# A change to a kernel

A Trainium2 kernel in raw Bass. Each change is traced through the code before it is run; then its result is given, and at the end why.

## The inputs

From the reference program:

~~~python
D_MODEL = 1024
BATCH = 1
SEQ = 1024
DEPTH = 1
DEC_BATCH = 8
DEC_SEQ = 1
PAST_LEN = 8192
PAGE_SIZE = 128
CHUNK = 128
A_WIDTH = D_MODEL
A_HEADS = 8
A_HEAD_DIM = A_WIDTH // A_HEADS
B_WIDTH = D_MODEL
B_GROUPS = 8
CONV_W = 3
FFN_HIDDEN = ((8 * D_MODEL // 3 + 255) // 256) * 256
EPS = 1e-6
IN_COLS = 2 * A_WIDTH + 3 * B_WIDTH + 2 * D_MODEL
SPLITS = (A_WIDTH, 2 * A_WIDTH, 2 * A_WIDTH + B_WIDTH, 2 * A_WIDTH + 2 * B_WIDTH,
          2 * A_WIDTH + 3 * B_WIDTH, 2 * A_WIDTH + 3 * B_WIDTH + D_MODEL)
kernel_name = "hybrid_sgu_shortconv_decoder_step"
_drawn_inputs = setup_inputs
def setup_inputs(seed: int = 0) -> dict:
    key = jax.random.key(seed)
    ks = jax.random.split(key, 24)
    f32 = jnp.float32
    nrm = lambda k, shape, s: (jax.random.normal(k, shape, f32) * s)
    gain = lambda k, shape: (1.0 + 0.05 * jax.random.normal(k, shape, f32))
    return {
        "x_prompt": nrm(ks[0], (BATCH, SEQ, D_MODEL), 1.0),
        "x_sample": nrm(ks[1], (DEC_BATCH, DEC_SEQ, D_MODEL), 1.0),
        "state_conv": nrm(ks[2], (DEPTH, DEC_BATCH, CONV_W - 1, B_WIDTH), 0.5),
        "mix_pre_g": gain(ks[3], (DEPTH, D_MODEL)),
        "mix_post_g": gain(ks[4], (DEPTH, D_MODEL)),
        "w_in": nrm(ks[5], (DEPTH, D_MODEL, IN_COLS), D_MODEL ** -0.5),
        "sgu_ln_g": gain(ks[6], (DEPTH, A_WIDTH)),
        "sgu_ln_b": nrm(ks[7], (DEPTH, A_WIDTH), 0.02),
        "w_s": nrm(ks[8], (DEPTH, A_HEADS, CHUNK, CHUNK), CHUNK ** -0.5),
        "b_s": 1.0 + nrm(ks[9], (DEPTH, A_HEADS, CHUNK), 0.1),
        "conv_w": nrm(ks[10], (DEPTH, CONV_W, B_WIDTH), CONV_W ** -0.5),
        "w_a_out": nrm(ks[11], (DEPTH, A_WIDTH, D_MODEL), A_WIDTH ** -0.5),
        "w_b_out": nrm(ks[12], (DEPTH, B_WIDTH, D_MODEL), B_WIDTH ** -0.5),
        "w_o": nrm(ks[13], (DEPTH, D_MODEL, D_MODEL), D_MODEL ** -0.5),
        "ffn_pre_g": gain(ks[14], (DEPTH, D_MODEL)),
        "ffn_post_g": gain(ks[15], (DEPTH, D_MODEL)),
        "w_gate": nrm(ks[16], (DEPTH, D_MODEL, FFN_HIDDEN), D_MODEL ** -0.5),
        "w_up": nrm(ks[17], (DEPTH, D_MODEL, FFN_HIDDEN), D_MODEL ** -0.5),
        "w_down": nrm(ks[18], (DEPTH, FFN_HIDDEN, D_MODEL), FFN_HIDDEN ** -0.5),
    }
def setup_inputs(seed=0):
    import zlib
    import numpy as np
    out = dict(_drawn_inputs(seed))
    spreads = {}
    factors = {'sgu_ln_b': 2.875}
    for name, (base, spread) in spreads.items():
        noise = np.random.default_rng([zlib.crc32(name.encode()), seed]).standard_normal(out[name].shape)
        drawn = base * np.exp(spread * noise) if base else spread * noise
        out[name] = __import__('jax').numpy.asarray(drawn.astype(out[name].dtype))
    for name, factor in factors.items():
        out[name] = (out[name] * factor).astype(out[name].dtype)
    return out
~~~

## The kernel

This version passes the check below. Parts that the changes do not touch are left out, as marked.

~~~python
from contextlib import ExitStack
import numpy as np
import concourse.bass as bass
from concourse import mybir
D = 1024
SEQ = 1024
NS = 8
TOK = NS + SEQ
KT = D // 128
CH = 3
CW = TOK // CH
FFN = 2816
EPS = 1e-6
PAIRS = FFN // 256
COL_U, COL_V, COL_B, COL_C, COL_X, COL_RA, COL_RB = (i * D for i in range(7))
# ... lines 16 to 18 left out
R_B = R_C + 3 * KT
R_O = R_B + 2 * KT
R_F = R_O + CH * KT
R_LOOP = R_F + 4
# ... lines 23 to 29 stand in the diff
    f32, f32r, i32 = mybir.dt.float32, mybir.dt.float32r, mybir.dt.int32
    ALU, ACT = mybir.AluOpType, mybir.ActivationFunctionType
    MUL, ADD, SUB = ALU.mult, ALU.add, ALU.subtract
    ds = bass.ds
    xt_dram = nc.dram_tensor("xt_dram", [128, KT, TOK], f32, kind="Internal").ap()
    ctx = ExitStack()
    with ctx:
        def sb(name, shape, dt=f32):
# ... lines 38 to 47 stand in the diff
        hid = op_lo
        g = sb("g", [128, KT, TOK])
        gv = g[:, :, 0:D]
        stage = [sb(f"stage{i}", [128, D]) for i in range(2)]
        ring_hi = [sb(f"ring_hi{i}", [128, D], f32r) for i in range(2)]
        ring_lo = [sb(f"ring_lo{i}", [128, D], f32r) for i in range(2)]
        tmp = [sb(f"tmp{i}", [128, TOK + 2]) for i in range(8)]
        ident = sb("ident", [128, 128])
        ones = sb("ones", [128, 128])
        par_rows = sb("par_rows", [P_ROWS, 128])
        par = sb("par", [128, P_ROWS])
        hist = sb("hist", [128, KT, 2, NS])
        ws00 = sb("ws00", [128, KT])
        mix_s = sb("mix_s", [128, KT, NS])
# ... lines 62 to 68 stand in the diff
        x_rows = [tmp[0], tmp[1]]
        x_norm, x_save, pre_gain, v_smp, ws_t, ws_rows = tmp[2:8]
        hist_rows = tmp[5]
# ... lines 72 to 77 stand in the diff
            return ap.rearrange("p (c w) -> p c w", c=CH)
        def flat2(t, m):
            return t[:, ds(m, 1), :].rearrange("p a n -> p (a n)")
        def flat3(t, m):
# ... lines 82 to 84 left out
        def tokens(t):
            return (128, NS + 128 * t) if t < 8 else (NS, 0)
# ... lines 87 to 90 left out
        pre_in, ws_in, row_in, ws00_in = sem("pre_in"), sem("ws_in"), sem("row_in"), sem("ws00_in")
# ... lines 92 to 101 left out
        w_in_done = [sem("w_loaded0"), sem("w_loaded1")]
        w_hi, pool_hi, w_lo = sem("w_hi"), sem("pool_hi"), sem("w_lo")
        acc_full = sem("acc_full")
        u_gelu, head_scaled, head_ready = sem("u_gelu"), sem("head_scaled"), sem("head_ready")
        mixed, mix_biased, u_prod = sem("mixed"), sem("mix_biased"), sem("u_prod")
        op_hi_done, op_lo_done = sem("op_hi_done"), sem("op_lo_done")
        a_sig, a_out = sem("a_sig"), sem("a_out")
        c_copied, cx_done, conv_step, h_conv, c_prod = sem("c_copied"), sem("cx_done"), sem("conv_step"), sem("h_conv"), sem("c_prod")
        tail_turned, tail_copied, tail_saved, hist_saved = sem("tail_turned"), sem("tail_copied"), sem("tail_saved"), sem("hist_saved")
        b_sig, b_out, h_sum = sem("b_sig"), sem("b_out"), sem("h_sum")
        h_hi, h_lo = sem("h_hi"), sem("h_lo")
        xt_in = sem("xt_in")
        o_copied, o_sq, o_acc = sem("o_copied"), sem("o_sq"), sem("o_acc")
# ... lines 115 to 124 stand in the diff
            def x_load(t):
                rows, _ = tokens(t)
                if t >= 2:
                    sp.wait_ge(raw_turned, t - 1)
                    sp.wait_ge(x_scaled, t - 1)
                src = x_prompt[0, 128 * t:128 * t + 128, :] if t < 8 else x_sample[:, 0, :]
                sp.dma_start(x_rows[t % 2][0:rows, 0:D], src).then_inc(x_in[t % 2], 16)
            def wv_load(k):
                sp.dma_start(gv[:, k, :], w_in[0, 128 * k:128 * k + 128, COL_V:COL_V + D]).then_inc(wv_in[k], 16)
            def load(slot, src):
                sp.dma_start(stage[slot][:, :].rearrange("p (k c) -> p k c", k=src.shape[1]), src) \
                    .then_inc(w_in_done[slot], 16)
            def columns(w, at):
                return w.rearrange("(k p) n -> p k n", p=128)[:, :, ds(at, 128)]
            def down(j, half):
                return w_down[0].rearrange("(j k p) n -> p j k n", p=128, k=2)[:, ds(j, 1), :, 512 * half:512 * half + 512] \
                    .rearrange("p a k n -> p (a k) n")
# ... lines 142 to 165 left out
            with sp.Fori(0, KT // 2) as i:
                for n in range(6):
                    at = sp.snap((COL_C, COL_X, COL_B)[n % 3] + n // 3 * 128 + i * 256)
                    sp.wait_ge(w_lo, R_C + 6 * i + n - 1)
                    load(n % 2, columns(w_in[0], at))
            with sp.Fori(1, KT + 1) as n:
# ... lines 172 to 193 stand in the diff
                    load(n % 2, columns((w_gate, w_up)[n % 2][0], at))
# ... lines 195 to 208 stand in the diff
            sp.wait_ge(xt_saved, 16 * 9)
        @block.gpsimd
        def _(pool):
            pool.memset(ident[:, :], 0.0).then_inc(consts, 1)
            pool.memset(ones[:, :], 1.0).then_inc(consts, 1)
            pool.memset(eps, EPS).then_inc(consts, 1)
            pool.wait_ge(consts, 3)
            pool.affine_select(out=ident[:, :], in_=ident[:, :], compare_op=ALU.not_equal, fill=1.0, base=0,
                               pattern=[[-1, 128]], channel_multiplier=1).then_inc(consts, 1)
            pool.wait_ge(ws_in, 16)
# ... lines 219 to 245 stand in the diff
                ins = None
                for n, (w, x) in enumerate(((w_h, x_h), (w_h, x_l), (w_l, x_h))):
                    for o, xc in zip(out, x):
                        ins = pe.matmul(o, w, xc, start=first and n == 0, stop=last and n == 2)
                return ins
            def parts(x, k, n=CH):
                return [x[:, k, CW * c:CW * c + CW] for c in range(n)]
            def unit(slot, grp, x_h, x_l):
                out = [ps[:, 3 * grp + c, 0:CW] for c in range(CH)]
                for k in range(KT):
                    w = slice(128 * k, 128 * k + 128)
                    ins = three(out, ring_hi[slot][:, w], ring_lo[slot][:, w], parts(x_h, k), parts(x_l, k), k == 0, k == KT - 1)
                ins.then_inc(acc_full, 1)
# ... lines 259 to 274 left out
            def v_tile(t):
# ... lines 276 to 280 left out
                for k in range(KT):
# ... lines 282 to 284 left out
                    ins = three(out, xn_hi[:, k, at:at + 128], xn_lo[:, k, at:at + 128], w_h, w_l, k == 0, k == KT - 1)
# ... lines 286 to 290 left out
            for t in range(9):
                v_tile(t)
                if t + 2 < 9:
                    turn(t + 2)
# ... lines 295 to 301 stand in the diff
                        pe.transpose(ps[:, 4, 128 + 16 * k:144 + 16 * k], hist_rows[0:2 * NS, 128 * k:128 * k + 128],
                                     ident[0:2 * NS, 0:2 * NS])
                    for h in range(KT):
                        ins = pe.transpose(ps[:, 6 + h // 4, 128 * (h % 4):128 * (h % 4) + 128],
                                           ws_rows[:, 128 * h:128 * h + 128], ident[:, :])
                    ins.then_inc(const_turned, 1)
# ... lines 308 to 371 left out
            def norm_sum(n, at):
                pe.matmul(ps[:, 6 + n % 2, 0:CW], ones[:, :], at, start=True, stop=True).then_inc(n_sum, 1)
            def first_norm(c):
                pe.wait_ge(o_acc, KT * (c + 1))
                norm_sum(0, tmp[3][:, 0:CW])
            def second_norm(c):
# ... lines 378 to 420 stand in the diff
                    for k in range(2):
                        w = slice(512 * k + 128 * (m % 4), 512 * k + 128 * (m % 4) + 128)
                        at = ((j - 1) % 2) * 2 + k
                        x_h, x_l = ([hid[:, ds(o + at, 1), CW * c:CW * c + CW].rearrange("p a n -> p (a n)") for c in range(CH)]
                                    for o in (0, 4))
                        ins = three([ps[:, 3 * (m % 2) + c, 0:CW] for c in range(CH)],
                                    ring_hi[slot][:, w], ring_lo[slot][:, w], x_h, x_l, k == 0, k == 1)
                    ins.then_inc(acc_full, 1)
            with nc.Fori(1, PAIRS, engines=[mybir.EngineType.PE], hint_back_edge=True) as j:
# ... lines 430 to 454 stand in the diff
                act.dma_start(hist_rows[NS * n:NS * n + NS, 0:D], state_conv[0, :, n, :]).then_inc(row_in, 16)
            act.dma_start(ws_rows[:, 0:D].rearrange("p (h j) -> p h j", h=KT), w_s[0].rearrange("h i j -> i h j")).then_inc(ws_in, 16)
            with nc.allow_non_contiguous_dma(reason="8 scalars to each partition"):
                act.dma_start(ws00[:, :], w_s[0, :, 0, 0:1].rearrange("h a -> a h").to_broadcast((128, KT))).then_inc(ws00_in, 16)
            act.dma_start(conv_sample[0, :, 0, :], state_conv[0, :, 1, :]).then_inc(hist_saved, 16)
            for counted in (a_sig, b_sig):
                act.sem_inc(counted, START)
# ... lines 462 to 510 left out
            def ring_split(s, loads):
                act.wait_ge(w_in_done[s], 16 * loads)
                act.activation(ring_hi[s][:, :], stage[s][:, :], ACT.Copy).then_inc(w_hi, 1)
# ... lines 514 to 556 left out
            def b_gate(m):
                act.wait_ge(acc_full, FREE + R_B + 2 * m + 1)
                act.wait_ge(b_out, START + m)
                act.activation(chunks(act_out[:, 0:TOK]), group(0), ACT.Sigmoid).then_inc(b_sig, 1)
            with act.Fori(0, KT - 1) as m:
                b_gate(m)
                ring_split(0, R_B // 2 + m + 2)
# ... lines 564 to 636 stand in the diff
            def link(ins):
                links[0] += 1
                ins.then_inc(chain, 1)
                dve.wait_ge(chain, links[0])
            def rsqrt(y, a, t):
                link(dve.tensor_scalar(y.bitcast(i32), a.bitcast(i32), -0.5, float(0x5F3759DF), MUL, ADD))
                for _ in range(3):
                    link(dve.tensor_tensor(t, y, y, MUL))
                    link(dve.scalar_tensor_tensor(t, t, -0.5, a, MUL, MUL))
                    link(dve.scalar_tensor_tensor(y, t, 1.5, y, ADD, MUL))
# ... lines 647 to 768 left out
            def b_combine(m):
                dve.wait_ge(acc_full, FREE + R_B + 2 * m + 2)
                dve.wait_ge(b_sig, START + m + 1)
                dve.wait_ge(h_sum, START + m)
                dve.tensor_tensor(chunks(prod[:, 0:TOK]), group(1), chunks(act_out[:, 0:TOK]), MUL).then_inc(b_out, 1)
                dve.wait_ge(b_out, START + m + 1)
                dve.tensor_tensor(flat2(g, m), flat2(g, m), prod[:, 0:TOK], ADD).then_inc(h_sum, 1)
            def h_rest(m):
                dve.wait_ge(h_hi, m + 1)
                dve.tensor_tensor(xn_lo[:, m, :], g[:, m, :], xn_hi[:, m, :].bitcast(f32), SUB).then_inc(h_lo, 1)
            dve.wait_ge(op_lo_done, START + 2 * KT)
            with dve.Fori(0, KT - 1) as m:
# ... lines 781 to 788 stand in the diff
                dve.tensor_scalar(base_t, ps[:, 6 + n, 0:CW], 1.0 / D, EPS, MUL, ADD).then_inc(n_base, 1)
                dve.wait_ge(n_sqrt, 2 * c + n + 1)
                link(dve.reciprocal(inv, root))
                link(dve.tensor_tensor(work, inv, inv, MUL))
                link(dve.scalar_tensor_tensor(work, work, -0.5, base_t, MUL, MUL))
                link(dve.scalar_tensor_tensor(inv, work, 1.5, inv, ADD, MUL))
# ... lines 795 to 845 stand in the diff
                dve.tensor_tensor(chunks(prod[:, 0:TOK]), group(1), chunks(act_out[:, 0:TOK]), MUL).then_inc(f_prod, 1)
                dve.wait_ge(f_prod, 2 * j + i + 1)
# ... lines 848 to 884 stand in the diff
         ("conv_sample", (1, NS, 2, D)), ("v_sample", (1, NS, 1, D))]
def kernel(**inputs):
    import concourse.bacc as bacc
# ... lines 888 to 899 left out
~~~

## The check

Each version is built for the chip and then run in the instruction-level simulator with its race detector on. The run must end, and the outputs must be finite and agree with the reference within bounds. A version can fail by a data race, a semaphore race, a deadlock, NaN or inf, wrong values, a read of memory that it has not written, or a refusal by the build. The simulator fills memory that was never written with NaN and refuses most reads of bytes that still belong to an earlier tile. The race detector takes semaphore waits and drains, with what follows from them, as order. Queue order serves between TensorE's matmuls and transposes, except in the row-tile case below; on another engine it does not order a compute instruction's write after an earlier compute instruction's read, whatever the distance. It also counts as data races, when nothing orders them, two engines on one PSUM bank and 32-partition quadrant, reads included; two matmuls from different row tiles of one tiling mode into one bank and quadrant; and two Pool instructions in which different Q7 cores both read or both write the same 16 partitions, the cores being counted from each operand's start partition. A wait on an engine's compute instruction covers its earlier compute instructions. Most reads of SBUF or PSUM bytes last written under another tensor's name are refused, padding included.

## Change 1, to the kernel above

~~~diff
--- before.py
+++ after.py
@@ -23,7 +23,9 @@
 R_END = R_F + 6 * PAIRS
 FREE = 9
 START = 1
-P_POST, P_PRE, P_CONV, P_ROWS = 0, KT, 2 * KT, 5 * KT
+P_POST, P_PRE, P_OUT, P_CONV, P_ROWS = 0, KT, 2 * KT, 3 * KT, 6 * KT
+O_SLOTS, O_STAGES, O_UNITS = 6, 4, CH * KT
+Y_TILES = [8, 0, 1, 2, 3, 4, 5, 6, 7]
 def build(nc, x_prompt, x_sample, state_conv, mix_pre_g, mix_post_g, w_in, sgu_ln_g, sgu_ln_b, w_s,
           b_s, conv_w, w_a_out, w_b_out, w_o, ffn_pre_g, ffn_post_g, w_gate, w_up, w_down,
           y_prompt, y_sample, conv_prompt, conv_sample, v_sample):
@@ -38,10 +40,13 @@
             return ctx.enter_context(nc.sbuf_tensor(name, shape, dt))
         def sem(name):
             return ctx.enter_context(nc.semaphore(name))
-        xn_hi = sb("xn_hi", [128, KT, TOK], f32r)
-        xn_lo = sb("xn_lo", [128, KT, TOK], f32r)
         tile_bytes = KT * TOK * 4
         op_at = (nc.sbuf_usable_end - 2 * tile_bytes) // 32 * 32
+        xn_at = op_at - 2 * tile_bytes
+        xn_hi = nc.alloc_sbuf_tensor_at("xn_hi", [128, KT, TOK], f32r, offset=xn_at)
+        xn_lo = nc.alloc_sbuf_tensor_at("xn_lo", [128, KT, TOK], f32r, offset=xn_at + tile_bytes)
+        y_sq = nc.alloc_sbuf_tensor_at("y_sq", [128, KT, TOK], f32, offset=xn_at)
+        x1_rows = nc.alloc_sbuf_tensor_at("x1_rows", [128, 8, D], f32, offset=xn_at + tile_bytes)
         op_hi = nc.alloc_sbuf_tensor_at("op_hi", [128, KT, TOK], f32r, offset=op_at)
         op_lo = nc.alloc_sbuf_tensor_at("op_lo", [128, KT, TOK], f32r, offset=op_at + tile_bytes)
         xt = nc.alloc_sbuf_tensor_at("xt", [128, KT, TOK], f32, offset=op_at)
@@ -62,7 +67,7 @@
         tail = sb("tail", [128, 2 + NS, KT])
         tail_out = sb("tail_out", [(2 + NS) * KT, 128])
         small = sb("small", [128, 64])
-        assert nc.sbuf_base <= op_at, (nc.sbuf_base, op_at)
+        assert nc.sbuf_base <= xn_at, (nc.sbuf_base, xn_at)
         eps = small[:, 60:61]
         warm = small[:, 61:62]
         ps = ctx.enter_context(nc.psum_tensor("ps", [128, 8, 512], f32))
@@ -72,6 +77,13 @@
         act_out, v_head, prod, ln_g, ln_b = tmp[0:5]
         b_rows = tmp[7]
         c_in = tmp[1]
+        o_stage = [stage[0], stage[1], tmp[7], tmp[1]]
+        o_ring = [(ring_hi[n][:, :], ring_lo[n][:, :]) for n in range(2)] \
+            + [(op_lo[:, k, 0:D], op_lo[:, k + 1, 0:D]) for k in (2, 6, 0, 4)]
+        o_sum, o_square = tmp[3][:, 0:CW], [tmp[3][:, CW:2 * CW], tmp[3][:, 2 * CW:3 * CW]]
+        x1_sum = tmp[4][:, 0:CW]
+        gain_diag = tmp[3][:, 0:D].rearrange("p (m n) -> p m n", m=KT)
+        y_rows = [tmp[5], tmp[6], tmp[7]]
         def group(i):
             return ps[:, 3 * i:3 * i + 3, 0:CW]
         def chunks(ap):
@@ -115,10 +127,20 @@
         n_sum, n_sqrt, n_base, n_step = sem("n_sum"), sem("n_sqrt"), sem("n_base"), sem("n_step")
         x1_done, x1_sq, x1_total, x1n_ready, x1n_hi, x1n_lo = sem("x1_done"), sem("x1_sq"), sem("x1_total"), sem("x1n_ready"), sem("x1n_hi"), sem("x1n_lo")
         f_silu, f_prod, hid_hi, hid_lo, f_acc = sem("f_silu"), sem("f_prod"), sem("hid_hi"), sem("hid_lo"), sem("f_acc")
-        post_in, y_turned, y_sumsq, y_scaled, y_ready = sem("post_in"), sem("y_turned"), sem("y_sumsq"), sem("y_scaled"), sem("y_ready")
-        y_out = [sem("y_out0"), sem("y_out1")]
-        def base(j):
-            return FREE + R_LOOP + 12 * (j - 1)
+        o_in = [sem(f"o_in{n}") for n in range(O_STAGES)]
+        p0_silu, p0_prod, p0_hi, p0_lo = sem("p0_silu"), sem("p0_prod"), sem("p0_hi"), sem("p0_lo")
+        diag_ready = sem("diag_ready")
+        x1_turned, x1_rows_done = sem("x1_turned"), sem("x1_rows_done")
+        y_acc, y_squared, y_mean = sem("y_acc"), sem("y_squared"), sem("y_mean")
+        y_summed, y_turned, y_ready = sem("y_summed"), sem("y_turned"), sem("y_ready")
+        y_out = [sem(f"y_out{n}") for n in range(3)]
+        def pair(j):
+            return 12 * j + FREE + R_F
+        def token_source(y):
+            t = Y_TILES[y]
+            return x1_rows[:, t, :] if t < 8 else tmp[1][:, 0:D]
+        def y_banks(y):
+            return 6 if y in (6, 8) else 4
         block = ctx.enter_context(nc.Block())
         @block.sync
         def _(sp):
@@ -172,22 +194,22 @@
                 for s, (w, c0) in enumerate(((w_in[0], COL_RB), (w_b_out[0], 0))):
                     sp.wait_ge(w_lo, R_B + 2 * n - 2 + s - 1)
                     load(s, columns(w, n * 128 + c0 - 128))
-            for s in range(2):
-                sp.wait_ge(w_lo, R_O + s - 1)
-                load(s, columns(w_o[0], s * 128))
-            sp.wait_ge(acc_full, FREE + R_O)
-            sp.dma_start(xt[:, :, :], xt_dram).then_inc(xt_in, 16)
-            for n in range(2, CH * KT):
-                sp.wait_ge(w_lo, R_O + n - 1)
-                load(n % 2, columns(w_o[0], n % KT * 128))
-            for n in range(8):
-                sp.wait_ge(w_lo, R_F + n - 1)
-                load(n % 2, columns((w_gate, w_up)[n % 2][0], n // 2 * 128))
+            sp.wait_ge(op_lo_done, START + 2 * KT)
+            for n in range(O_UNITS + 4):
+                sp.wait_ge(w_lo, R_O + n + 1 - (O_STAGES if n >= O_STAGES else 2))
+                src = columns(w_o[0], n % KT * 128) if n < O_UNITS else columns((w_gate, w_up)[n % 2][0], (n - O_UNITS) // 2 * 128)
+                sp.dma_start(o_stage[n % O_STAGES][:, 0:D].rearrange("p (k c) -> p k c", k=KT), src).then_inc(o_in[n % O_STAGES], 16)
+                if n == O_STAGES - 1:
+                    sp.wait_ge(acc_full, FREE + R_O)
+                    sp.dma_start(xt[:, :, :], xt_dram).then_inc(xt_in, 16)
+            for n in range(4):
+                sp.wait_ge(w_lo, R_LOOP + n - 1)
+                load(n % 2, columns((w_gate, w_up)[n % 2][0], 256 + n // 2 * 128))
             with sp.Fori(1, PAIRS - 1) as j:
                 for n in range(2):
-                    pair = sp.snap(j - 1)
+                    before = sp.snap(j - 1)
                     sp.wait_ge(w_lo, R_LOOP + 6 * j - 2 + n - 1)
-                    load(n, down(pair, n))
+                    load(n, down(before, n))
                 for n in range(4):
                     at = sp.snap(j * 256 + 256 + n // 2 * 128)
                     sp.wait_ge(w_lo, R_LOOP + 6 * j + n - 1)
@@ -195,14 +217,13 @@
             for n in range(4):
                 sp.wait_ge(w_lo, R_LOOP + 6 * (PAIRS - 1) - 2 + n - 1)
                 load(n % 2, down(PAIRS - 2 + n // 2, n % 2))
-            sp.dma_start(tmp[7][:, 0:D], ffn_post_g[0:1, :].to_broadcast((128, D))).then_inc(post_in, 16)
-            for t in range(9):
+            for y, t in enumerate(Y_TILES):
                 rows, _ = tokens(t)
-                sp.wait_ge(y_ready, t + 1)
+                sp.wait_ge(y_ready, y + 1)
                 dst = y_prompt[0, 128 * t:128 * t + 128, :] if t < 8 else y_sample[:, 0, :]
-                sp.dma_start(dst, tmp[5 + t % 2][0:rows, 0:D]).then_inc(y_out[t % 2], 16)
-            sp.wait_ge(y_out[0], 16 * 5)
-            sp.wait_ge(y_out[1], 16 * 4)
+                sp.dma_start(dst, y_rows[y % 3][0:rows, 0:D]).then_inc(y_out[y % 3], 16)
+            for n in range(3):
+                sp.wait_ge(y_out[n], 16 * 3)
             sp.wait_ge(vs_out, 16)
             sp.wait_ge(hist_saved, 16)
             sp.wait_ge(tail_saved, 16 * (1 + NS))
@@ -219,27 +240,24 @@
             wsv = ws_rows[:, 0:D].rearrange("p (h j) -> p h j", h=KT)
             pool.affine_select(out=wsv, in_=wsv, compare_op=ALU.is_ge, fill=0.0, base=0,
                                pattern=[[0, KT], [-1, 128]], channel_multiplier=1).then_inc(ws_masked, 1)
-            def rest(s):
-                pool.tensor_tensor(ring_lo[s][:, :], stage[s][:, :], ring_hi[s][:, :].bitcast(f32), SUB) \
-                    .then_inc(w_lo, 1)
-            def split(r, count):
-                pool.wait_ge(w_in_done[r % 2], 16 * (r // 2 + 1))
-                pool.wait_ge(acc_full, FREE + r - 1)
-                pool.tensor_copy(ring_hi[r % 2][:, :], stage[r % 2][:, :]).then_inc(pool_hi, 1)
-                pool.wait_ge(pool_hi, count)
-                rest(r % 2)
-            split(0, 1)
-            split(1, 2)
+            def rest(src, hi, lo):
+                pool.tensor_tensor(lo, src, hi.bitcast(f32), SUB).then_inc(w_lo, 1)
+            for r in range(2):
+                pool.wait_ge(w_in_done[r], 16)
+                pool.tensor_copy(ring_hi[r][:, :], stage[r][:, :]).then_inc(pool_hi, 1)
+                pool.wait_ge(pool_hi, r + 1)
+                rest(stage[r][:, :], ring_hi[r][:, :], ring_lo[r][:, :])
             with pool.Fori(1, R_O // 2) as i:
                 for s in range(2):
                     pool.wait_ge(w_hi, 2 * i + s - 1)
-                    rest(s)
-            for r in range(R_O, R_F + 2):
-                split(r, r - R_O + 3)
-            with pool.Fori(R_F // 2 + 1, R_END // 2) as i:
+                    rest(stage[s][:, :], ring_hi[s][:, :], ring_lo[s][:, :])
+            for n in range(O_UNITS + 4):
+                pool.wait_ge(w_hi, R_O + n - 1)
+                rest(o_stage[n % O_STAGES][:, 0:D], *o_ring[n % O_SLOTS])
+            with pool.Fori(R_LOOP // 2, R_END // 2) as i:
                 for s in range(2):
-                    pool.wait_ge(w_hi, 2 * i + s - 1 - (R_F + 2 - R_O))
-                    rest(s)
+                    pool.wait_ge(w_hi, 2 * i + s - 1)
+                    rest(stage[s][:, :], ring_hi[s][:, :], ring_lo[s][:, :])
         @block.tensor
         def _(pe):
             def three(out, w_h, w_l, x_h, x_l, first, last):
@@ -295,7 +313,7 @@
                 if t == 7:
                     pe.wait_ge(raw_copied, 9)
                     pe.wait_ge(xn_lo_done, 9)
-                    pe.wait_ge(row_in, 16 * 5)
+                    pe.wait_ge(row_in, 16 * 6)
                     pe.wait_ge(ws_masked, 1)
                     pe.transpose(ps[:, 4, 0:P_ROWS], par_rows[:, :], ident[0:P_ROWS, 0:P_ROWS])
                     for k in range(KT):
@@ -378,43 +396,50 @@
                 pe.wait_ge(x1_total, c + 1)
                 norm_sum(1, tmp[4][:, 0:CW])
             pe.wait_ge(b_sig, START + KT)
-            pe.wait_ge(b_out, START + KT)
-            pe.wait_ge(h_lo, KT)
             pe.wait_ge(tail_copied, 1)
+            def chunk_unit(n, x_h, x_l, c, bank):
+                w_h, w_l = o_ring[n % O_SLOTS]
+                t = slice(CW * c, CW * c + CW)
+                for k in range(KT):
+                    w = slice(128 * k, 128 * k + 128)
+                    ins = three([ps[:, bank, 0:CW]], w_h[:, w], w_l[:, w], [x_h[:, k, t]], [x_l[:, k, t]], k == 0, k == KT - 1)
+                ins.then_inc(acc_full, 1)
             for c in range(CH):
+                pe.wait_ge(h_lo, KT + c)
                 for m in range(KT):
                     n = KT * c + m
                     pe.wait_ge(w_lo, R_O + n + 1)
+                    if n == 3:
+                        pe.wait_ge(b_out, START + KT + 2)
                     if n >= 6:
                         pe.wait_ge(o_copied, n - 5)
-                    for k in range(KT):
-                        w = slice(128 * k, 128 * k + 128)
-                        t = slice(CW * c, CW * c + CW)
-                        ins = three([ps[:, n % 6, 0:CW]], ring_hi[n % 2][:, w], ring_lo[n % 2][:, w],
-                                    [xn_hi[:, k, t]], [xn_lo[:, k, t]], k == 0, k == KT - 1)
-                    ins.then_inc(acc_full, 1)
+                    chunk_unit(n, xn_hi, xn_lo, c, n % 6)
                     if c and m == 0:
                         first_norm(c - 1)
                     if c and m == 5:
                         second_norm(c - 1)
-            first_norm(CH - 1)
-            second_norm(CH - 1)
-            pe.wait_ge(x1n_lo, CH)
-            pe.wait_ge(o_copied, CH * KT)
-            for n in range(4):
-                pe.wait_ge(w_lo, R_F + n + 1)
-                if n == 2:
-                    pe.wait_ge(f_silu, 1)
-                if n == 3:
-                    pe.wait_ge(f_prod, 1)
-                unit(n % 2, n % 2, xn_hi, xn_lo)
-            def down(j, gates):
+            for c in range(CH):
+                pe.wait_ge(x1n_lo, c + 1)
+                for f in range(4):
+                    n = 4 * c + f
+                    pe.wait_ge(w_lo, R_F + f + 1)
+                    if n < 6:
+                        pe.wait_ge(o_copied, O_UNITS - 5 + n)
+                    else:
+                        pe.wait_ge((p0_silu, p0_prod)[n % 2], (n - 6) // 2 + 1)
+                    chunk_unit(O_UNITS + f, xn_hi, xn_lo, c, n % 6)
+                    if n == 0:
+                        first_norm(CH - 1)
+                    if n == 5:
+                        second_norm(CH - 1)
+            def down(j):
+                pe.wait_ge(p0_lo, 6)
                 pe.wait_ge(hid_lo, 2 * j)
                 for m in range(KT):
                     slot = m // 4
                     if m % 4 == 0:
-                        pe.wait_ge(w_lo, R_LOOP + 6 * (j - 1) + gates + slot + 1)
-                    if m < 2 and gates:
+                        pe.wait_ge(w_lo, R_LOOP + 6 * (j - 1) + 4 + slot + 1)
+                    if m < 2:
                         pe.wait_ge((f_silu, f_prod)[m], 2 * j + 2)
                     else:
                         pe.wait_ge(f_acc, START + 8 * j - 8 + m)
@@ -430,25 +455,62 @@
                 for n in range(4):
                     pe.wait_ge(w_lo, R_LOOP + 6 * (j - 1) + n + 1)
                     if n < 2:
+                        pe.wait_ge(p0_silu, 5 + n)
+                        if n:
+                            pe.wait_ge(p0_prod, 6)
                         pe.wait_ge(f_acc, START + 8 * j - 8 + n)
                     pe.wait_ge((f_silu, f_prod)[n % 2], 2 * j + n // 2)
                     unit(n % 2, n % 2, xn_hi, xn_lo)
-                down(j, 4)
-            down(PAIRS, 0)
-            pe.wait_ge(f_acc, START + 1 + 8 * PAIRS)
-            for t in range(9):
+                down(j)
+            def turn_x1(t):
                 _, at = tokens(t)
-                if t >= 2:
-                    pe.wait_ge(y_ready, t - 1)
-                for b, src in ((2 * (t % 2), g), (4 + 2 * (t % 2), xt)):
-                    for k in range(KT):
-                        ins = pe.transpose(ps[:, b + k // 4, 128 * (k % 4):128 * (k % 4) + 128],
-                                           src[:, k, at:at + 128], ident[:, :])
+                if t:
+                    pe.wait_ge(x1_rows_done, t)
+                for k in range(KT):
+                    ins = pe.transpose(ps[:, 6 + k // 4, 128 * (k % 4):128 * (k % 4) + 128], xt[:, k, at:at + 128], ident[:, :])
+                ins.then_inc(x1_turned, 1)
+            def turn_y(y):
+                _, at = tokens(Y_TILES[y])
+                pe.wait_ge(y_squared, KT * (y // 3 + 1))
+                if y:
+                    pe.wait_ge(y_mean, y)
+                for k in range(KT):
+                    ins = pe.matmul(ps[:, 3, y:y + 1], y_sq[:, k, at:at + 128], ones[:, 0:1], start=k == 0, stop=k == KT - 1)
+                ins.then_inc(y_summed, 1)
+                if y >= 1:
+                    pe.wait_ge(y_ready, y if y < 7 and y != 6 else y - 1)
+                if y == 6:
+                    pe.wait_ge(x1_rows_done, 9)
+                b = y_banks(y)
+                for k in range(KT):
+                    ins = pe.matmul(ps[:, b + k // 4, 128 * (k % 4):128 * (k % 4) + 128], g[:, k, at:at + 128],
+                                    gain_diag[:, k, :], start=True, stop=True)
                 ins.then_inc(y_turned, 1)
+            pe.wait_ge(w_lo, R_END)
+            pe.wait_ge(hid_lo, 2 * PAIRS)
+            pe.wait_ge(f_acc, START + 1 + 8 * (PAIRS - 1))
+            pe.wait_ge(diag_ready, 1)
+            for q in range(CH * KT):
+                c, m = divmod(q, KT)
+                if q >= 3:
+                    pe.wait_ge(y_acc, q - 2)
+                for k in range(2):
+                    w = slice(512 * k + 128 * (m % 4), 512 * k + 128 * (m % 4) + 128)
+                    at = (PAIRS - 1) % 2 * 2 + k
+                    t = slice(CW * c, CW * c + CW)
+                    ins = three([ps[:, q % 3, 0:CW]], ring_hi[m // 4][:, w], ring_lo[m // 4][:, w],
+                                [hid[:, at, t]], [hid[:, at + 4, t]], k == 0, k == 1)
+                ins.then_inc(acc_full, 1)
+                if q % 2 and q <= 17:
+                    turn_x1(q // 2)
+                if q >= 11 and q % 8 in (3, 5, 7):
+                    turn_y((q - 8) // 8 * 3 + (q % 8 - 3) // 2)
+            for y in range(6, 9):
+                turn_y(y)
         @block.scalar
         def _(act):
             act.dma_start(pre_gain[:, 0:D], mix_pre_g[0:1, :].to_broadcast((128, D))).then_inc(pre_in, 16)
-            for n, src in enumerate((mix_post_g, ffn_pre_g)):
+            for n, src in enumerate((mix_post_g, ffn_pre_g, ffn_post_g)):
                 act.dma_start(par_rows[KT * n:KT * n + KT, :], src[0].rearrange("(k p) -> k p", p=128)).then_inc(row_in, 16)
             act.dma_start(par_rows[P_CONV:P_ROWS, :], conv_w[0].rearrange("w (k p) -> (w k) p", p=128)).then_inc(row_in, 16)
             for n in range(2):
@@ -564,73 +626,100 @@
                 act.wait_ge(acc_full, FREE + R_B + 2 * m + 2)
                 ring_split(1, R_B // 2 + m + 2)
             b_gate(KT - 1)
-            for m in range(KT):
+            def o_split(n):
+                act.wait_ge(o_in[n % O_STAGES], 16 * (n // O_STAGES + 1))
+                act.activation(o_ring[n % O_SLOTS][0], o_stage[n % O_STAGES][:, 0:D], ACT.Copy).then_inc(w_hi, 1)
+            o_split(0)
+            for m in range(KT - 1):
                 act.wait_ge(h_sum, START + m + 1)
                 act.activation(xn_hi[:, m, :], g[:, m, :], ACT.Copy).then_inc(h_hi, 1)
+            for c in range(CH):
+                t = slice(CW * c, CW * c + CW)
+                act.wait_ge(h_sum, START + KT + c)
+                act.activation(xn_hi[:, KT - 1, t], g[:, KT - 1, t], ACT.Copy).then_inc(h_hi, 1)
+                o_split(c + 1)
+            for n in range(CH + 1, O_SLOTS):
+                o_split(n)
             def sqrt(n, c):
                 act.wait_ge(n_base, 2 * c + n + 1)
                 act.activation(tmp[5][:, CW:2 * CW], tmp[5][:, 0:CW], ACT.Sqrt).then_inc(n_sqrt, 1)
             def o_norm(c, step):
                 t = slice(CW * c, CW * c + CW)
-                if step == 0:
-                    sqrt(0, c)
-                elif step == 1:
-                    act.wait_ge(x1_done, KT * (c + 1))
-                    act.activation(g[:, :, t], xt[:, :, t], ACT.Square).then_inc(x1_sq, 1)
-                elif step == 2:
-                    sqrt(1, c)
+                if step in (0, 3):
+                    sqrt(step // 3, c)
+                    return
+                n = 2 * c + (step - 1) % 3
+                half = slice(KT // 2 * (n % 2), KT // 2 * (n % 2) + KT // 2)
+                if step < 3:
+                    act.wait_ge(x1_done, n + 1)
+                    act.activation(g[:, half, t], xt[:, half, t], ACT.Square).then_inc(x1_sq, 1)
                 else:
-                    act.wait_ge(x1n_ready, KT * (c + 1))
-                    act.activation(xn_hi[:, :, t], g[:, :, t], ACT.Copy).then_inc(x1n_hi, 1)
+                    act.wait_ge(x1n_ready, n + 1)
+                    act.activation(xn_hi[:, half, t], g[:, half, t], ACT.Copy).then_inc(x1n_hi, 1)
             act.activation(warm, eps, ACT.Sqrt)
             for c in range(CH):
                 for m in range(KT):
                     n = KT * c + m
                     act.wait_ge(acc_full, FREE + R_O + n + 1)
-                    act.activation(g[:, m, CW * c:CW * c + CW], ps[:, n % 6, 0:CW], ACT.Copy).then_inc(o_copied, 1)
-                    act.wait_ge(o_copied, n + 1)
+                    act.activation(g[:, m, CW * c:CW * c + CW], ps[:, n % 6, 0:CW], ACT.Copy, scale=par[:, P_POST + m:P_POST + m + 1])
                     if n >= 2:
                         act.wait_ge(o_acc, n - 1)
-                    act.activation(tmp[n % 2][:, 0:CW], g[:, m, CW * c:CW * c + CW], ACT.Square).then_inc(o_sq, 1)
-                    if c and m in (0, 3, 5, 7):
-                        o_norm(c - 1, (0, 3, 5, 7).index(m))
-            for step in range(4):
-                o_norm(CH - 1, step)
-            act.activation(warm, eps, ACT.Silu)
+                    act.activation(o_square[n % 2], ps[:, n % 6, 0:CW], ACT.Square).then_inc(o_copied, 1)
+                    if n + O_SLOTS < O_UNITS + 4:
+                        o_split(n + O_SLOTS)
+                    if c:
+                        for step in {0: (0,), 2: (1,), 3: (2,), 5: (3,), 6: (4,), 7: (5,)}.get(m, ()):
+                            o_norm(c - 1, step)
             def gate(j, i):
                 act.activation(chunks(act_out[:, 0:TOK]), group(0), ACT.Silu).then_inc(f_silu, 1)
             def hidden(j, i):
                 act.wait_ge(f_prod, 2 * j + i + 1)
                 act.activation(flat2(hid, (j % 2) * 2 + i), prod[:, 0:TOK], ACT.Copy).then_inc(hid_hi, 1)
-            for i in range(2):
-                act.wait_ge(acc_full, FREE + R_F + 2 * i + 1)
-                if i:
-                    act.wait_ge(f_prod, 1)
-                gate(0, i)
-                ring_split(0, R_F // 2 + i + 2)
-                act.wait_ge(acc_full, FREE + R_F + 2 * i + 2)
-                ring_split(1, R_F // 2 + i + 2)
-                hidden(0, i)
+            def first_gate(n):
+                act.wait_ge(acc_full, FREE + R_F + 2 * n + 1)
+                if n >= 3:
+                    act.wait_ge(p0_prod, n - 2)
+                act.activation(act_out[:, CW * (n % 3):CW * (n % 3) + CW], ps[:, 2 * n % 6, 0:CW], ACT.Silu).then_inc(p0_silu, 1)
+            def first_hidden(n):
+                t = slice(CW * (n // 2), CW * (n // 2) + CW)
+                act.wait_ge(p0_prod, n + 1)
+                act.activation(hid[:, n % 2, t], prod[:, CW * (n % 3):CW * (n % 3) + CW], ACT.Copy).then_inc(p0_hi, 1)
+            o_norm(CH - 1, 0)
+            first_gate(0)
+            first_hidden(0)
+            first_gate(1)
+            first_hidden(1)
+            for step in range(1, 6):
+                o_norm(CH - 1, step)
+            for n in range(2, 6):
+                first_gate(n)
+                if n >= 4:
+                    act.wait_ge(acc_full, FREE + R_F + 9 + n - 4)
+                    ring_split(n - 4, R_O // 2 + 1)
+                first_hidden(n)
             with act.Fori(1, PAIRS) as j:
                 for i in range(2):
-                    act.wait_ge(acc_full, FREE + R_LOOP - 12 + 12 * j + 2 * i + 1)
+                    act.wait_ge(acc_full, pair(j) + 2 * i + 1)
                     act.wait_ge(f_prod, 2 * j + i)
                     gate(j, i)
-                    ring_split(0, R_LOOP // 2 - 3 + 3 * j + i + 2)
-                    act.wait_ge(acc_full, FREE + R_LOOP - 12 + 12 * j + 2 * i + 2)
-                    ring_split(1, R_LOOP // 2 - 3 + 3 * j + i + 2)
+                    ring_split(0, R_O // 2 - 3 + 3 * j + i + 2)
+                    act.wait_ge(acc_full, pair(j) + 2 * i + 2)
+                    ring_split(1, R_O // 2 - 3 + 3 * j + i + 2)
                     hidden(j, i)
                 for half in range(2):
-                    act.wait_ge(acc_full, FREE + R_LOOP - 12 + 12 * j + 8 + 4 * half)
-                    ring_split(half, R_LOOP // 2 - 3 + 3 * j + 4)
-            for t in range(9):
-                rows, _ = tokens(t)
-                act.wait_ge(y_turned, t + 1)
-                if t:
-                    act.wait_ge(y_sumsq, t)
-                act.activation(tmp[3][0:rows, 0:D].rearrange("p (a n) -> p a n", a=2),
-                               ps[0:rows, 2 * (t % 2):2 * (t % 2) + 2, :], ACT.Square,
-                               accum_out=small[0:rows, 9 + t:10 + t]).then_inc(y_sumsq, 1)
+                    act.wait_ge(acc_full, pair(j) + 8 + 4 * half)
+                    ring_split(half, R_O // 2 - 3 + 3 * j + 4)
+            for q in range(CH * KT):
+                c, m = divmod(q, KT)
+                t = slice(CW * c, CW * c + CW)
+                act.wait_ge(y_acc, q + 1)
+                act.activation(y_sq[:, m, t], g[:, m, t], ACT.Square).then_inc(y_squared, 1)
+                if q % 2 and q <= 17:
+                    x = q // 2
+                    rows, _ = tokens(x)
+                    act.wait_ge(x1_turned, x + 1)
+                    dst = token_source(Y_TILES.index(x))
+                    act.activation(dst[0:rows].rearrange("p (a n) -> p a n", a=2), ps[0:rows, 6:8, :], ACT.Copy).then_inc(x1_rows_done, 1)
         @block.vector
         def _(dve):
             links = [0]
@@ -781,8 +870,19 @@
                 b_combine(m)
             for m in range(KT - 1):
                 h_rest(m)
-            b_combine(KT - 1)
-            h_rest(KT - 1)
+            m = KT - 1
+            dve.wait_ge(acc_full, FREE + R_O)
+            dve.wait_ge(b_sig, START + KT)
+            dve.wait_ge(h_sum, START + m)
+            for c in range(CH):
+                t = slice(CW * c, CW * c + CW)
+                dve.tensor_tensor(prod[:, t], ps[:, 3 + c, 0:CW], act_out[:, t], MUL).then_inc(b_out, 1)
+                dve.wait_ge(b_out, START + KT + c)
+                dve.tensor_tensor(g[:, m, t], g[:, m, t], prod[:, t], ADD).then_inc(h_sum, 1)
+            for c in range(CH):
+                t = slice(CW * c, CW * c + CW)
+                dve.wait_ge(h_hi, KT + c)
+                dve.tensor_tensor(xn_lo[:, m, t], g[:, m, t], xn_hi[:, m, t].bitcast(f32), SUB).then_inc(h_lo, 1)
             base_t, root, inv, work = (tmp[5][:, 0:CW], tmp[5][:, CW:2 * CW], tmp[5][:, 2 * CW:3 * CW], tmp[6][:, 0:CW])
             def o_rsqrt(n, c):
                 dve.wait_ge(n_sum, 2 * c + n + 1)
@@ -795,51 +895,77 @@
             def o_norm(c):
                 t = slice(CW * c, CW * c + CW)
                 gc, xc = g[:, :, t], xt[:, :, t]
+                gains = par[:, P_PRE:P_PRE + KT].unsqueeze(2).to_broadcast((128, KT, CW))
+                halves = [slice(0, KT // 2), slice(KT // 2, KT)]
+                inv_half = inv.unsqueeze(1).to_broadcast((128, KT // 2, CW))
                 o_rsqrt(0, c)
-                link(dve.tensor_tensor(gc, gc, inv.unsqueeze(1).to_broadcast((128, KT, CW)), MUL))
+                dve.wait_ge(xt_in, 16)
                 yield
-                dve.wait_ge(xt_in, 16)
-                for m in range(KT):
-                    dve.scalar_tensor_tensor(xt[:, m, t], g[:, m, t], par[:, P_POST + m:P_POST + m + 1], xt[:, m, t], MUL, ADD) \
-                        .then_inc(x1_done, 1)
-                    if m == 3:
-                        yield
+                for h in halves:
+                    link(dve.tensor_tensor(g[:, h, t], g[:, h, t], inv_half, MUL))
+                    dve.tensor_tensor(xt[:, h, t], xt[:, h, t], g[:, h, t], ADD).then_inc(x1_done, 1)
+                    yield
                 yield
-                dve.wait_ge(x1_sq, c + 1)
-                dve.tensor_reduce(tmp[4][:, 0:CW], gc.rearrange("p m n -> p n m"), mybir.AxisListType.X, ADD).then_inc(x1_total, 1)
-                yield
+                dve.wait_ge(x1_sq, 2 * c + 2)
+                dve.tensor_reduce(x1_sum, gc.rearrange("p m n -> p n m"), mybir.AxisListType.X, ADD).then_inc(x1_total, 1)
                 yield
                 o_rsqrt(1, c)
                 yield
-                for m in range(KT):
-                    dve.scalar_tensor_tensor(g[:, m, t], xt[:, m, t], par[:, P_PRE + m:P_PRE + m + 1], inv, MUL, MUL) \
-                        .then_inc(x1n_ready, 1)
-                    if m == 3:
-                        yield
-                yield
-                dve.wait_ge(x1n_hi, c + 1)
-                dve.tensor_tensor(xn_lo[:, :, t], gc, xn_hi[:, :, t].bitcast(f32), SUB).then_inc(x1n_lo, 1)
+                for n, h in enumerate(halves):
+                    for m in range(h.start, h.stop):
+                        ins = dve.scalar_tensor_tensor(g[:, m, t], xt[:, m, t], par[:, P_PRE + m:P_PRE + m + 1], inv, MUL, MUL)
+                    ins.then_inc(x1n_ready, 1)
+                    yield
+                for n, h in enumerate(halves):
+                    dve.wait_ge(x1n_hi, 2 * c + n + 1)
+                    ins = dve.tensor_tensor(xn_lo[:, h, t], g[:, h, t], xn_hi[:, h, t].bitcast(f32), SUB)
+                ins.then_inc(x1n_lo, 1)
                 yield
             dve.wait_ge(vs_out, 16)
             steps = iter(())
             for c in range(CH):
                 for m in range(KT):
                     n = KT * c + m
-                    dve.wait_ge(o_sq, n + 1)
+                    dve.wait_ge(o_copied, n + 1)
                     if m == 0:
                         if c:
                             dve.wait_ge(n_sum, 2 * c - 1)
-                        dve.tensor_copy(tmp[3][:, 0:CW], tmp[n % 2][:, 0:CW]).then_inc(o_acc, 1)
+                        dve.tensor_copy(o_sum, o_square[n % 2]).then_inc(o_acc, 1)
                     else:
                         dve.wait_ge(o_acc, n)
-                        dve.tensor_tensor(tmp[3][:, 0:CW], tmp[3][:, 0:CW], tmp[n % 2][:, 0:CW], ADD).then_inc(o_acc, 1)
+                        dve.tensor_tensor(o_sum, o_sum, o_square[n % 2], ADD).then_inc(o_acc, 1)
                     next(steps, None)
                 for _ in steps:
                     pass
                 steps = o_norm(c)
+            for counted in (f_prod, hid_lo):
+                dve.sem_inc(counted, 2)
+            def first_product(n):
+                t = slice(CW * (n % 3), CW * (n % 3) + CW)
+                dve.wait_ge(acc_full, FREE + R_F + 2 * n + 2)
+                dve.wait_ge(p0_silu, n + 1)
+                if n >= 3:
+                    dve.wait_ge(p0_lo, n - 2)
+                dve.tensor_tensor(prod[:, t], ps[:, (2 * n + 1) % 6, 0:CW], act_out[:, t], MUL).then_inc(p0_prod, 1)
+            def first_rest(n):
+                t = slice(CW * (n // 2), CW * (n // 2) + CW)
+                dve.wait_ge(p0_hi, n + 1)
+                dve.tensor_tensor(hid[:, 4 + n % 2, t], prod[:, CW * (n % 3):CW * (n % 3) + CW], hid[:, n % 2, t].bitcast(f32), SUB) \
+                    .then_inc(p0_lo, 1)
+            next(steps)
+            next(steps)
+            first_product(0)
+            next(steps)
+            first_rest(0)
+            next(steps)
+            first_product(1)
+            next(steps)
+            first_rest(1)
             for _ in steps:
                 pass
-            dve.wait_ge(x1n_lo, CH)
+            for n in range(2, 6):
+                first_product(n)
+                first_rest(n)
             dve.memset(g[:, :, :], 0.0).then_inc(f_acc, START + 1)
             def hidden(j, i):
                 dve.wait_ge(hid_lo, 2 * j + i)
@@ -848,37 +974,41 @@
                 dve.wait_ge(hid_hi, 2 * j + i + 1)
                 at = (j % 2) * 2 + i
                 dve.tensor_tensor(flat2(hid, at + 4), prod[:, 0:TOK], flat2(hid, at).bitcast(f32), SUB).then_inc(hid_lo, 1)
-            def add_down(j, before):
+            with dve.Fori(1, PAIRS) as j:
+                for i in range(2):
+                    dve.wait_ge(acc_full, pair(j) + 2 * i + 2)
+                    dve.wait_ge(f_silu, 2 * j + i + 1)
+                    hidden(j, i)
                 for m in range(KT):
-                    dve.wait_ge(acc_full, before + m + 1)
+                    dve.wait_ge(acc_full, pair(j) + 4 + m + 1)
                     dve.wait_ge(f_acc, START + 8 * j - 7)
                     dst = g[:, m, :].rearrange("p (c w) -> p c w", c=CH)
                     dve.tensor_tensor(dst, dst, group(m % 2), ADD).then_inc(f_acc, 1)
-            for i in range(2):
-                dve.wait_ge(acc_full, FREE + R_F + 2 * i + 2)
-                dve.wait_ge(f_silu, i + 1)
-                hidden(0, i)
-            with dve.Fori(1, PAIRS) as j:
-                for i in range(2):
-                    dve.wait_ge(acc_full, FREE + R_LOOP - 12 + 12 * j + 2 * i + 2)
-                    dve.wait_ge(f_silu, 2 * j + i + 1)
-                    hidden(j, i)
-                add_down(j, FREE + R_LOOP - 12 + 12 * j + 4)
-            add_down(PAIRS, base(PAIRS))
-            dve.wait_ge(post_in, 16)
-            for t in range(9):
-                rows, _ = tokens(t)
-                a, y, w = (small[0:rows, 44 + n:45 + n] for n in range(3))
-                dst = tmp[5 + t % 2][0:rows, 0:D].rearrange("p (a n) -> p a n", a=2)
-                dve.wait_ge(y_sumsq, t + 1)
-                link(dve.tensor_scalar(a, small[0:rows, 9 + t:10 + t], 1.0 / D, EPS, MUL, ADD))
-                rsqrt(y, a, w)
-                if t >= 2:
-                    dve.wait_ge(y_out[t % 2], 16 * (t // 2))
-                dve.scalar_tensor_tensor(dst, ps[0:rows, 2 * (t % 2):2 * (t % 2) + 2, :], y,
-                                         tmp[7][0:rows, 0:D].rearrange("p (a n) -> p a n", a=2), MUL, MUL).then_inc(y_scaled, 1)
-                dve.wait_ge(y_scaled, t + 1)
-                dve.tensor_tensor(dst, dst, ps[0:rows, 4 + 2 * (t % 2):6 + 2 * (t % 2), :], ADD).then_inc(y_ready, 1)
+            dve.tensor_tensor(gain_diag, ident[:, :].unsqueeze(1).to_broadcast((128, KT, 128)),
+                              par[:, P_OUT:P_OUT + KT].unsqueeze(2).to_broadcast((128, KT, 128)), MUL).then_inc(diag_ready, 1)
+            def finish(y):
+                rows, _ = tokens(Y_TILES[y])
+                a, r, w = (small[0:rows, 44 + n:45 + n] for n in range(3))
+                dve.wait_ge(y_summed, y + 1)
+                dve.tensor_scalar(a, ps[0:rows, 3, y:y + 1], 1.0 / D, EPS, MUL, ADD).then_inc(y_mean, 1)
+                dve.wait_ge(y_mean, y + 1)
+                rsqrt(r, a, w)
+                dve.wait_ge(y_turned, y + 1)
+                dve.wait_ge(x1_rows_done, min(9, Y_TILES[y] + 1))
+                if y >= 3:
+                    dve.wait_ge(y_out[y % 3], 16 * (y // 3))
+                b = y_banks(y)
+                dve.scalar_tensor_tensor(y_rows[y % 3][0:rows, 0:D].rearrange("p (a n) -> p a n", a=2), ps[0:rows, b:b + 2, :], r,
+                                         token_source(y)[0:rows].rearrange("p (a n) -> p a n", a=2), MUL, ADD).then_inc(y_ready, 1)
+            for q in range(CH * KT):
+                c, m = divmod(q, KT)
+                t = slice(CW * c, CW * c + CW)
+                dve.wait_ge(acc_full, pair(PAIRS) + q + 1)
+                dve.tensor_tensor(g[:, m, t], g[:, m, t], ps[:, q % 3, 0:CW], ADD).then_inc(y_acc, 1)
+                if q >= 12 and q % 8 in (0, 4, 6):
+                    finish((q - 12) // 8 * 3 + (q % 8 in (6,)) + 2 * (q % 8 == 0))
+            for y in range(5, 9):
+                finish(y)
 _INS = ["x_prompt", "x_sample", "state_conv", "mix_pre_g", "mix_post_g", "w_in", "sgu_ln_g", "sgu_ln_b", "w_s", "b_s",
         "conv_w", "w_a_out", "w_b_out", "w_o", "ffn_pre_g", "ffn_post_g", "w_gate", "w_up", "w_down"]
 _OUTS = [("y_prompt", (1, SEQ, D)), ("y_sample", (NS, 1, D)), ("conv_prompt", (1, 1, 2, D)),
~~~

### Trace

1. Hunks in order.
 - Constants: `P_OUT` rows, `O_SLOTS` 6, `O_STAGES` 4, `Y_TILES`.
 - SBUF: `xn_hi`/`xn_lo` move to `xn_at`; `y_sq` and `x1_rows` alias them.
 - Views: four `o_stage`, six `o_ring` (four in `op_lo`), `o_sum`, `o_square`, `gain_diag`, three `y_rows`.
 - Semaphores: new `o_in`, `p0_*`, `x1_turned`, `x1_rows_done`, `y_*`; `pair(j)` replaces `base(j)`.
 - SP: w_o and first gate/up loads through `o_in`; output stores in `Y_TILES` order.
 - Pool: `rest` takes operands.
 - PE: `chunk_unit` for w_o and pair 0; final down chunked over banks 0-2; `turn_x1` on banks 6-7, `turn_y` on bank 3 and 4-7.
 - ACT: `o_split`, `first_gate`, `first_hidden`, squares, x1 row copies.
 - DVE: chunked last `b_combine`, halved `o_norm`, `first_product`, `first_rest`, `finish`.

2. Space. `par_rows` stays 512 bytes per partition; `par` goes from 160 to 192. The tiles `xn_hi`, `xn_lo`, `op_hi` and `op_lo`, of 8*1032*4 = 33024 bytes each, existed before. `x1_rows` takes 32768 of 33024. Growth is 32 bytes plus rounding, so it likely still fits; the sum is not made here.

3. Weight ring counts. Before `o_split(0)`, ACT has made R_O-2 splits and Pool two. `o_split(n)` brings `w_hi` to R_O+n-1, which is Pool's `wait_ge(w_hi, R_O + n - 1)`. Stage reuse at n=4 waits `w_lo >= R_O+1`, the rest of unit 0, the earlier user of stage 0. At n=27 it waits R_O+24, unit 23. Slot reuse: ACT waits `acc_full` for unit n before splitting n+6. Closed.

4. Do the `op_lo` ring slots collide with hidden tiles? Slots 2,3,4,5 are rows 2-3, 6-7, 0-1, 4-5. Units 24-27 use slots 0-3. `first_hidden` writes rows 0,1 and `first_rest` rows 4,5, last read by units 22 and 23. Before `first_hidden(0)` runs, `acc_full >= FREE + R_F + 1` has passed in `first_gate(0)`, so units 22 and 23 are complete. Closed.

5. Chunked output projection. `h_lo` gets 7 from `h_rest` and 3 from chunks; PE waits KT+c = 8, 9, 10. Bank n%6 is freed by `o_copied >= n-5`, incremented after both ACT reads of the bank. `o_square[n % 2]` is rewritten after `o_acc >= n-1`. These close.

6. `o_norm` progress at c=1. DVE yields are rsqrt (m=0), halves (m=1,2), empty (m=3), total (m=4), rsqrt (m=5), gains (m=6,7). ACT runs step 0 at m=0, squares at m=2,3, sqrt at m=5, and copies at m=6,7. PE's `second_norm` at m=5 needs `x1_total` from DVE's m=4, which needs only unit 12's copy. No cycle here.

7. Pair 0. PE's local n runs 0..11 over banks n%6. For n=0, `o_copied >= 19` covers unit 18 on bank 0; for n=5, 24 covers unit 23. For n=6, `p0_silu >= 1`; for n=11, `p0_prod >= 3`. The final chunk's sums: `first_norm(2)` follows n=0, and `second_norm(2)` follows n=5 and needs `x1_total` 3. DVE produces that after `first_product(1)`, which needs unit n=3 and `p0_silu` 2. All are reachable, so pair 0 finishes. `pair(1)` = FREE+R_F+12 matches the 12 chunk units.

8. First trip of the pair loop, j=1. Old pair 0 called `gate(0, i)` and `hidden(0, i)` twice, leaving `f_silu` = 2, `hid_hi` = 2, `f_prod` = 2 and `hid_lo` = 2. Now pair 0 increments `p0_silu`, `p0_prod`, `p0_hi` and `p0_lo`. Who makes up the four old counts? DVE has `for counted in (f_prod, hid_lo): dve.sem_inc(counted, 2)`, which gives two of them. For `f_silu` and `hid_hi`, the ACT hunks have no matching line: between the calls to `first_gate` and `with act.Fori(1, PAIRS) as j:` nothing increments either. ACT's printed setup increments only `(a_sig, b_sig)`.

9. Could an unchanged, left-out line raise them? The same lines stood when `gate(0, i)` supplied the 2. The question is then whether the waits tolerate zero. PE, before its first unit of j=1: `pe.wait_ge((f_silu, f_prod)[n % 2], 2 * j + n // 2)` with n=0 is `f_silu >= 2`. The only printed increment of `f_silu` is in `gate`, first called at j=1 after `act.wait_ge(acc_full, pair(j) + 2 * i + 1)`, i.e. FREE+R_F+13. `acc_full` stands at FREE+R_F+12 and the 13th is PE's own unit n=0. PE waits for ACT's gate; ACT waits for PE's unit. DVE waits for `acc_full >= pair(1)+2`, Pool for `w_hi`, SP for `w_lo`. The cycle holds on every schedule.

10. Tail, checked independently. PSUM reuse: `turn_y(7)` on banks 4-5 waits `y_ready` 6, the finish of y=5; `turn_y(8)` on banks 6-7 waits 7, the finish of y=6. `turn_y(6)` waits `x1_rows_done` 9 before taking banks 6-7. Bank 3 column y waits `y_mean >= y`, after DVE's read of the preceding column. These close.

11. Does `finish(0)` wait for something later than itself? DVE reaches it at q=12, since (12-12)//8*3 = 0, with `y_acc` = 13. `Y_TILES[0]` is 8, so `dve.wait_ge(x1_rows_done, min(9, Y_TILES[y] + 1))` is 9. ACT makes the ninth increment at q=17 (x=8), after `act.wait_ge(y_acc, q + 1)`, i.e. 18. DVE produces `y_acc` 18 only at q=17, after `finish(0)`. PE's `turn_x1(8)` at q=17 also follows `y_acc >= 15`. This is a second cycle, in program order on DVE, and would stop the run even with the first absent.

12. Weighing. The loop-entry wait of step 9 is met first and does not depend on timing. The tail cycle of step 11 is equally certain but later. No data race was found in the places traced before them. The forecast is a run that stops with engines waiting on each other at the first trip of the pair loop.

Verdict before the run: it deadlocks (chance of passing: 3 in 100).

### Result

The version deadlocked.

~~~text
DeadlockException: Deadlock detected!
simulate(): machine quiescent with 42 timeline(s) still parked — deadlock:
  core 0 I-3296: parked on SemWait { wait: SyncWait { sync_type: semaphore, id: 183, ant_name: Some("f_silu"), wait_mode: sem_ge_reg, wait_value: None, wait_reg: Some("PE_tmp_3293") }, receive_overhead_ns: 29 }
  core 0 I-3313: parked 
~~~

## Trying a fix

Steps 8 and 9 found it: the parked `f_silu` wait, a register value, is PE's `2 * j`; the message is cut at I-3313. ACT must supply 2 to `f_silu` and `hid_hi`. Step 11's hidden `x1_rows_done` cycle is mended by turning x1 in `Y_TILES` order.

~~~diff
--- before.py
+++ after.py
@@ -464,5 +464,5 @@
                 down(j)
             def turn_x1(t):
-                _, at = tokens(t)
+                _, at = tokens(Y_TILES[t])
                 if t:
                     pe.wait_ge(x1_rows_done, t)
@@ -698,4 +698,6 @@
                     ring_split(n - 4, R_O // 2 + 1)
                 first_hidden(n)
+            for counted in (f_silu, hid_hi):
+                act.sem_inc(counted, 2)
             with act.Fori(1, PAIRS) as j:
                 for i in range(2):
@@ -717,7 +719,7 @@
                 if q % 2 and q <= 17:
                     x = q // 2
-                    rows, _ = tokens(x)
+                    rows, _ = tokens(Y_TILES[x])
                     act.wait_ge(x1_turned, x + 1)
-                    dst = token_source(Y_TILES.index(x))
+                    dst = token_source(x)
                     act.activation(dst[0:rows].rearrange("p (a n) -> p a n", a=2), ps[0:rows, 6:8, :], ACT.Copy).then_inc(x1_rows_done, 1)
         @block.vector
@@ -995,5 +997,5 @@
                 rsqrt(r, a, w)
                 dve.wait_ge(y_turned, y + 1)
-                dve.wait_ge(x1_rows_done, min(9, Y_TILES[y] + 1))
+                dve.wait_ge(x1_rows_done, y + 1)
                 if y >= 3:
                     dve.wait_ge(y_out[y % 3], 16 * (y // 3))
~~~

With both counts at 2, PE's first unit of j=1 starts, and DVE's `hid_hi` wait for 3 is met by the first loop write. In the tail, `finish(0)` needs one copied tile, made by ACT at q=1; every later finish finds its tile copied earlier. `tmp[1]` is now overwritten at q=1, long after Pool's last read of it. A fault in lines not printed, or a race in the rewritten tail, remains the risk. Chance of passing: 83 in 100.

The patched version passed the check.

The patched version passed, so the starting counts and the new x1 order together let the run end with right values; it was not run on a chip. The patch cures the fault, adds no wait and gives up no part of the change: tile 8's copy moves from q=17 to q=1, the others one turn later. No run tested the `Y_TILES` hunks alone, so the second cycle rests on the recount.

## Why change 1 failed

A `wait_ge` can pass only if the increments it needs can happen without it; both cycles break that rule. Before the change, pair 0's own `gate(0, i)` and `hidden(0, i)` raised the loop's counts, and the tail made its tiles in the order of their use. A chip would hang as well, since the cycles are in the semaphores; the Trainium skill's page "Debugging Trainium Hangs" lists unsatisfiable waits as a cause.

The trace in hindsight. The trace's verdict was right, and steps 8 and 9 decided it. Step 6 leaves a wait unnamed in "which needs only unit 12's copy": DVE's m=4 step for chunk 0 also runs `dve.wait_ge(x1_sq, 2 * c + 2)`, a wait for 2, met by ACT's squares at m=2 and m=3. Those squares stand before unit 12's copy in ACT's program, so the copy covers that wait and the step's conclusion holds. Step 9's doubt about left-out lines raising `f_silu` is settled by the first run. Step 11's second cycle recounts correctly, but the first run never got that far.

To carry over. When a peeled first iteration moves to its own semaphores, list every counter that the old iteration raised and check that each one the loop still waits on gets its starting value or has its waits renumbered. When tiles are consumed in a new order, check that the count each consumer waits for can be reached without that consumer going on.
